# A change to a kernel

A Trainium2 kernel in Tile. Each change is traced through the code before it is run; then its result is given, and at the end why.

## The inputs

From the reference program:

~~~python
D_MODEL = 1024
BATCH = 1
SEQ = 2048
DEPTH = 1
DEC_BATCH = 8
DEC_SEQ = 4
PAST_LEN = 16384
PAGE_SIZE = 128
MIX_WIDTH = D_MODEL
DN_WIDTH = MIX_WIDTH // 2
DN_HEADS = 4
DN_HEAD_DIM = DN_WIDTH // DN_HEADS
GLA_WIDTH = MIX_WIDTH - DN_WIDTH
GLA_HEADS = 4
GLA_HEAD_DIM = GLA_WIDTH // GLA_HEADS
GLA_GATE_RANK = 16
GLA_GATE_NORM = 16.0
CONV_WIDTH = 4
DN_CHUNK = 64
GLA_CHUNK = 16
D_FF = 4 * D_MODEL
EPS = 1e-6
IN_SIZES = (3 * DN_WIDTH, DN_WIDTH, DN_HEADS, DN_HEADS, GLA_WIDTH, GLA_WIDTH, GLA_WIDTH, GLA_WIDTH, GLA_GATE_RANK)
IN_COLS = 3 * DN_WIDTH + DN_WIDTH + 2 * DN_HEADS + 4 * GLA_WIDTH + GLA_GATE_RANK
kernel_name = "hymba_gdn_gla_adaln_step"
_drawn_inputs = setup_inputs
def setup_inputs(seed: int = 0) -> dict:
    key = jax.random.key(seed)
    ks = jax.random.split(key, 24)
    nrm = jax.random.normal
    dt = jnp.exp(jax.random.uniform(ks[10], (DEPTH, DN_HEADS)) * (math.log(0.1) - math.log(0.001)) + math.log(0.001))
    return {
        "x_prompt": nrm(ks[0], (BATCH, SEQ, D_MODEL), jnp.float32),
        "x_sample": nrm(ks[1], (DEC_BATCH, DEC_SEQ, D_MODEL), jnp.float32),
        "state_dn_conv": nrm(ks[2], (DEPTH, DEC_BATCH, CONV_WIDTH - 1, 3 * DN_WIDTH), jnp.float32),
        "state_dn": 0.5 * nrm(ks[3], (DEPTH, DEC_BATCH, DN_HEADS, DN_HEAD_DIM, DN_HEAD_DIM), jnp.float32),
        "state_gla": 0.5 * nrm(ks[4], (DEPTH, DEC_BATCH, GLA_HEADS, GLA_HEAD_DIM, GLA_HEAD_DIM), jnp.float32),
        "c_prompt": nrm(ks[5], (BATCH, D_MODEL), jnp.float32),
        "c_sample": nrm(ks[6], (DEC_BATCH, D_MODEL), jnp.float32),
        "w_ada": 0.5 * D_MODEL ** -0.5 * nrm(ks[7], (DEPTH, D_MODEL, 6 * D_MODEL), jnp.float32),
        "b_ada": 0.01 * nrm(ks[8], (DEPTH, 6 * D_MODEL), jnp.float32),
        "w_norm1": 1.0 + 0.02 * nrm(ks[9], (DEPTH, D_MODEL), jnp.float32),
        "w_in": D_MODEL ** -0.5 * nrm(ks[11], (DEPTH, D_MODEL, IN_COLS), jnp.float32),
        "w_conv": CONV_WIDTH ** -0.5 * nrm(ks[12], (DEPTH, CONV_WIDTH, 3 * DN_WIDTH), jnp.float32),
        "dn_a_log": jnp.log(jax.random.uniform(ks[13], (DEPTH, DN_HEADS), jnp.float32, 1.0, 16.0)),
        "dn_dt_bias": dt + jnp.log(-jnp.expm1(-dt)),
        "w_dn_norm": 1.0 + 0.02 * nrm(ks[14], (DEPTH, DN_HEAD_DIM), jnp.float32),
        "w_gla_g2": GLA_GATE_RANK ** -0.5 * nrm(ks[15], (DEPTH, GLA_GATE_RANK, GLA_WIDTH), jnp.float32),
        "b_gla_g": 0.1 * nrm(ks[16], (DEPTH, GLA_WIDTH), jnp.float32),
        "w_gla_norm": 1.0 + 0.02 * nrm(ks[17], (DEPTH, GLA_HEAD_DIM), jnp.float32),
        "w_o": MIX_WIDTH ** -0.5 * nrm(ks[18], (DEPTH, MIX_WIDTH, D_MODEL), jnp.float32),
        "w_norm2": 1.0 + 0.02 * nrm(ks[19], (DEPTH, D_MODEL), jnp.float32),
        "w_up": D_MODEL ** -0.5 * nrm(ks[20], (DEPTH, D_MODEL, D_FF), jnp.float32),
        "w_down": D_FF ** -0.5 * nrm(ks[21], (DEPTH, D_FF, D_MODEL), jnp.float32),
        "w_norm_f": 1.0 + 0.02 * nrm(ks[22], (D_MODEL,), jnp.float32),
    }
def setup_inputs(seed=0):
    import zlib
    import numpy as np
    out = dict(_drawn_inputs(seed))
    spreads = {}
    factors = {'w_dn_norm': 8.0, 'w_gla_norm': 8.0, 'w_norm2': 6.025, 'w_norm_f': 2.813}
    for name, (base, spread) in spreads.items():
        noise = np.random.default_rng([zlib.crc32(name.encode()), seed]).standard_normal(out[name].shape)
        drawn = base * np.exp(spread * noise) if base else spread * noise
        out[name] = __import__('jax').numpy.asarray(drawn.astype(out[name].dtype))
    for name, factor in factors.items():
        out[name] = (out[name] * factor).astype(out[name].dtype)
    return out
~~~

## The kernel

This version passes the check below. Parts that the changes do not touch are left out, as marked.

~~~python
from contextlib import ExitStack
import numpy as np
import concourse.bass as bass
import concourse.tile as tile
from concourse import mybir
from concourse._compat import with_exitstack
F32 = mybir.dt.float32
F32R = mybir.dt.float32r
BF16 = mybir.dt.bfloat16
I32 = mybir.dt.int32
AF = mybir.ActivationFunctionType
ALU = mybir.AluOpType
ADD, SUB, MUL, MAX, MIN = ALU.add, ALU.subtract, ALU.mult, ALU.max, ALU.min
P = 128
D = 1024
NG = 4
# ... lines 17 to 19 left out
OFF = [32, 0, 0, 0]
# ... lines 21 to 24 left out
def _consts():
    i = np.arange(P)
    f = {}
    f["ident"] = np.eye(P)
# ... lines 29 to 54 left out
    def pack(d, at):
        o = 0
        for k, v in d.items():
            at[k] = (o, v.shape[1])
            o += v.shape[1]
# ... lines 60 to 63 left out
def tile_trunk(ctx: ExitStack, tc: tile.TileContext, a: dict):
    nc = tc.nc
    V, S, G, T, Y = nc.vector, nc.scalar, nc.gpsimd, nc.tensor, nc.sync
# ... lines 67 to 69 left out
    pp = ctx.enter_context(tc.tile_pool(name="pp", bufs=1, space=bass.MemoryType.PSUM))
    def gps():
        return pp.tile([P, 512], F32, name="gps", bufs=2)
    def mps():
        return pp.tile([P, 512], F32, name="mps", bufs=3)
    def cps():
        return pp.tile([P, 512], F32, name="cps", bufs=3)
    hp = ctx.enter_context(tc.tile_pool(name="hp", bufs=4))
    stage = ctx.enter_context(ExitStack())
    mp = stage.enter_context(tc.tile_pool(name="mp", bufs=1))
    sp = stage.enter_context(tc.tile_pool(name="sp", bufs=2))
    S.preload_act_table_set("natural_log_exp_and_others")
    cf = const.tile([P, CF.shape[1]], F32, name="cf")
    Y.dma_start(out=cf, in_=a["cf"])
    cb = const.tile([P, CB.shape[1]], BF16, name="cb")
# ... lines 85 to 91 left out
    ident, ones, triu = c32("ident"), c32("ones"), c32("triu")
# ... lines 93 to 96 left out
    def load(name, shape):
        t = const.tile(shape, F32, name=name)
        Y.dma_start(out=t, in_=a[name])
        return t
    cT = sp.tile([P, 512], F32, name="on", bufs=1)[:, 0:256].rearrange("p (k c) -> p k c", k=8)
    Y.dma_start(out=cT, in_=a["cT"])
# ... lines 103 to 106 left out
    whn = load("w_hn", [P, 2])
    bg = load("b_gla", [P, 4])
    cst = load("st_conv", [P, 12, 8, 3])
    def sigm(x):
        V.tensor_scalar(out=x, in0=x, scalar1=1e18, scalar2=None, op0=MIN)
        S.activation(out=x, in_=x, func=AF.Ln, bias=1.0)
        S.activation(out=x, in_=x, func=AF.Exp, scale=-1.0)
    cs = const.tile([P, 8, 32], F32, name="cs")
    S.activation(out=cs, in_=cT, func=AF.Exp, scale=-1.0)
# ... lines 116 to 118 left out
    def ada(cb, wt):
        ps = cps()
        for hf in range(2):
            w = wt[hf]
            Y.dma_start(out=w, in_=a["w_ada"][hf * 512:hf * 512 + 512, cb * 512:cb * 512 + 512].rearrange("(k p) c -> p k c", p=P))
# ... lines 124 to 127 left out
        pt = cps()
        for j in range(4):
            T.matmul(pt[:, 32 * j:32 * j + 32], lhsT=ms[:, j * P:(j + 1) * P], rhs=c32("id32"), start=True, stop=True)
        V.tensor_tensor(out=modT[:, 4 * cb:4 * cb + 4, :], in0=pt[:, 0:128].rearrange("p (j r) -> p j r", j=4)[:, :, 0:9],
                        in1=bada[:, 4 * cb:4 * cb + 4].unsqueeze(2).broadcast_to([P, 4, 9]), op=ADD)
    def mid_tiles():
        return [mp.tile([P, 4, 512], F32, name=t) for t in ("vt", "Um")]
# ... lines 135 to 137 left out
    def split(src, n=1024, nk=8):
        raw = wp.tile([P, 1088], F32, name="raw")
        Y.dma_start(out=raw[:, 0:n], in_=src)
        hi = wp.tile([P, 1088], F32R, name="wh")[:, 0:n]
        lo = wp.tile([P, 1088], F32R, name="wl")[:, 0:n]
        S.copy(out=hi, in_=raw[:, 0:n])
# ... lines 144 to 151 left out
    def proj(g, blk, h):
        w = split(a["w_in"][blk])
        out = []
        for c0, c1 in BLK[g]:
            ps = gps()
            prod(ps[:, 0:c1 - c0], w, (lambda k: h[0][:, k, c0:c1], lambda k: h[1][:, k, c0:c1]), range(8), range(8))
            out.append((ps[:, 0:c1 - c0], c0, c1))
        return out
    def sq_add(acc, k, x, eng=V):
        n = acc.shape[-1]
# ... lines 162 to 167 left out
    def sq_end(g, acc):
        tg = TG[g]
        rb = sp.tile([P, 544], F32, name="cv")
        for c0, c1 in BLK[g]:
            ps = mps()[:, 0:c1 - c0]
# ... lines 173 to 175 left out
        S.activation(out=r, in_=v, func=AF.Ln)
        S.activation(out=r, in_=r, func=AF.Exp, scale=-0.5)
# ... lines 178 to 183 left out
    def prep_h(g):
        off, tg = OFF[g], TG[g]
        hi = hp.tile([P, 8, 544], F32R, name="hb")
        lo = hp.tile([P, 8, 544], F32R, name="hb")
        wt = None
        xq = mid_tiles()
        for q in range(2):
            Y.dma_start(out=xq[q], in_=a["xT0"][:, 4 * q:4 * q + 4, 32:544] if g == 0 else a["xT"][g - 1, :, 4 * q:4 * q + 4, :])
        acc = sp.tile([P, 544], F32, name="cv")
        if g == 0:
            xs = sp.tile([P, 512], F32, name="t2", bufs=3)[:, 0:256].rearrange("p (k t) -> p k t", k=8)
            Y.dma_start(out=xs, in_=a["xT0"][:, :, 0:32])
# ... lines 196 to 202 left out
        if g == 0:
            wt = [hp.tile([P, 8, 544], F32, name="hb").rearrange("p k t -> p (k t)") for _ in range(2)]
# ... lines 205 to 230 left out
    def ts_tiles(g):
        v = mp.tile([P, 4, 256], F32, name="v", bufs=2)
        sm = sp.tile([P, 4, 16], F32, name="gsm")
        vs = sms = None
        if g == 0:
            vs = sp.tile([32, 256], F32, name="vs")
            sms = sp.tile([32, 16], F32, name="gsms")
        return v, sm, vs, sms
    def proj_ts(g, which, h, dst, q):
        nsm = 8 if which == 0 else 16
        nco = 256 + nsm
        v, sm, vs, sms = dst
        wh, wl = split(a["w_ts%d" % which][q], 4 * nco, 4)
        for n in ([-1] if g == 0 else []) + list(range(4)):
            ps = gps()[:, 0:nco]
            c0 = 0 if n < 0 else OFF[g] + n * P
            for kk in range(4):
                for i, (hh, w) in enumerate(((0, wh), (0, wl), (1, wh))):
                    T.matmul(ps, lhsT=h[hh][:, 4 * q + kk, c0:c0 + P], rhs=w[:, kk, :],
                             start=(kk == 0 and i == 0), stop=(kk == 3 and i == 2))
            vd, sd = (vs, sms[:, 0:nsm]) if n < 0 else (v[:, n, :], sm[:, n, 0:nsm])
            pv, pd = (ps[0:32, 0:256], ps[0:32, 256:nco]) if n < 0 else (ps[:, 0:256], ps[:, 256:nco])
            if q == 0:
                S.copy(out=vd, in_=pv)
                V.tensor_copy(out=sd, in_=pd)
# ... lines 256 to 261 stand in the diff
    def gate(g, ct, h, blk):
        for ps, c0, c1 in proj(g, blk, h):
            e = sp.tile([P, 512], F32, name="e", bufs=3)[:, 0:c1 - c0]
            S.activation(out=e, in_=ps, func=AF.Exp, scale=-1.0)
            sigm(e)
            V.tensor_tensor(out=e, in0=ps, in1=e, op=MUL)
# ... lines 268 to 281 stand in the diff
            S.activation(out=j[0:r], in_=src[:, n, :], func=AF.Square, accum_out=acc[:, n:n + 1])
    def rsq(dst, src, mul, add, r):
        n = src.shape[-1]
        t = sp.tile([P, 8], F32, name="rsqt")
        V.tensor_scalar(out=t[0:r, 0:n], in0=src, scalar1=mul, scalar2=add, op0=MUL, op1=ADD)
        G.tensor_tensor(out=dst, in0=t[0:r, 0:n], in1=mhalf[0:r, 0:n], op=ALU.pow)
    Sg = [None] * 4
    Sd = [None] * 4
    g2s = const.tile([P, 512], F32R, name="g2s")
    wg2 = sp.tile([P, 512], F32, name="oc", bufs=1)[0:16]
    Y.dma_start(out=wg2, in_=a["w_g2"])
# ... lines 293 to 298 left out
    def gate_rank(g, sm, sms):
        off = OFF[g]
        todo = [(sm, 4, P, off)] + ([(sms, 1, 32, 0)] if g == 0 else [])
        for src, nt, r, c in todo:
            ps = mps()
            for n in range(nt):
                T.transpose(out=ps[0:16, n * r:(n + 1) * r], in_=src[:, n, :] if nt == 4 else src, identity=ident[0:r, 0:r])
            w = nt * r
            S.copy(out=ggT[0:16, c:c + w], in_=ps[0:16, 0:w])
            S.copy(out=ggT[64:80, c:c + w], in_=ps[0:16, 0:w])
            V.tensor_tensor(out=ggT[32:48, c:c + w], in0=ps[0:16, 0:w], in1=ggT[0:16, c:c + w].bitcast(F32), op=SUB)
    B3 = "p (b s) -> p b s"
    N4 = "p (n s) -> p n s"
    def gla_pre(g, hd):
        off, tg = OFF[g], TG[g]
        B = sp.tile([P, 544], F32, name="gB", bufs=1)
        for c0, c1 in BLK[g]:
            ps = mps()[:, 0:c1 - c0]
            T.matmul(ps, lhsT=g2s[:, hd * P:(hd + 1) * P], rhs=ggT[:, c0:c1], start=True, stop=True)
            e = sp.tile([P, 512], F32, name="e", bufs=3)[:, 0:c1 - c0]
            S.activation(out=e, in_=ps, func=AF.Abs, bias=bg[:, hd:hd + 1])
            S.activation(out=e, in_=e, func=AF.Exp, scale=-1.0)
            S.activation(out=e, in_=e, func=AF.Ln, bias=1.0)
            V.tensor_scalar(out=B[:, c0:c1], in0=ps, scalar1=bg[:, hd:hd + 1], scalar2=0.0, op0=ADD, op1=MIN)
            G.tensor_tensor(out=B[:, c0:c1], in0=B[:, c0:c1], in1=e, op=SUB)
        V.tensor_tensor_scan(out=B[:, 0:tg], data0=cbf("reset")[:, 32 - off:32 - off + tg], data1=B[:, 0:tg],
                             initial=0.0, op0=MUL, op1=ADD)
        Bp = B[:, off:tg]
        Bb = Bp.rearrange(B3, s=32)
        Bm = Bb[:, :, 15]
        Bl = Bp.rearrange(N4, s=P)[:, :, 127]
        arg = sp.tile([P, 512], F32, name="e", bufs=3)
        V.tensor_tensor(out=arg.rearrange(B3, s=32), in0=Bb, in1=Bm.unsqueeze(2).broadcast_to([P, 16, 32]), op=SUB)
        Kd = sp.tile([P, 512], F32, name="gK")
        S.activation(out=Kd, in_=arg, func=AF.Exp, scale=-1.0 / 16)
        Qm = sp.tile([P, 512], F32, name="gQ")
        S.activation(out=Qm, in_=arg, func=AF.Exp, scale=1.0 / 16)
        ex = sp.tile([P, 4, 6], F32, name="ex")
        el = sp.tile([P, 16], F32, name="el")
        eq = sp.tile([P, 16], F32, name="eq")
        eb = sp.tile([P, 4], F32, name="eb")
        Bm4 = Bm.rearrange("p (n i) -> p n i", i=4)
        o = 0
        for I in range(1, 4):
            V.tensor_tensor(out=ex[:, :, o:o + I], in0=Bm4[:, :, I:I + 1].broadcast_to([P, 4, I]), in1=Bm4[:, :, 0:I], op=SUB)
            o += I
        V.tensor_tensor(out=el.rearrange("p (n i) -> p n i", i=4), in0=Bl.unsqueeze(2).broadcast_to([P, 4, 4]), in1=Bm4, op=SUB)
        S.activation(out=ex, in_=ex, func=AF.Exp, scale=1.0 / 16)
        S.activation(out=el, in_=el, func=AF.Exp, scale=1.0 / 16)
        S.activation(out=eq, in_=Bm, func=AF.Exp, scale=1.0 / 16)
        S.activation(out=eb, in_=Bl, func=AF.Exp, scale=1.0 / 16)
        kqs = None
        if g == 0:
# ... lines 352 to 373 stand in the diff
        lq = mp.tile([P, 2, 512], F32, name="NL", bufs=2)
        kl, qd = lq[:, 0], lq[:, 1]
        V.tensor_tensor(out=kl.rearrange(B3, s=32), in0=Kd.rearrange(B3, s=32),
                        in1=el.unsqueeze(2).broadcast_to([P, 16, 32]), op=MUL)
        V.tensor_tensor(out=qd.rearrange(B3, s=32), in0=Qm.rearrange(B3, s=32),
                        in1=eq.unsqueeze(2).broadcast_to([P, 16, 32]), op=MUL)
        ko = sp.tile([P, 4, 6, 32], F32, name="ko", bufs=1)
        K4 = Kd.rearrange("p (n j s) -> p n j s", j=4, s=32)
        o = 0
        for I in range(1, 4):
# ... lines 384 to 386 left out
        K3 = Kd.rearrange(N4, s=P)
        Q3 = Qm.rearrange(N4, s=P)
        ps = mps()
        for n in range(4):
            T.transpose(out=ps[:, n * P:(n + 1) * P], in_=kl[:, n * P:(n + 1) * P], identity=ident)
        kd = sp.tile([P, 4, P], F32, name="gkd", bufs=1)
        S.copy(out=kd, in_=ps.rearrange(N4, s=P))
        at = sp.tile([P, 4, P], F32, name="gat", bufs=1)
        G.memset(at, 0.0)
        pa = mps().rearrange(N4, s=P)
        for I in range(4):
# ... lines 398 to 402 left out
        for I in range(1, 4):
# ... lines 404 to 407 left out
        for I in range(4):
            i0, i1 = 32 * I, 32 * I + 32
            V.copy_predicated(out=at[0:i1, :, i0:i1], mask=tmask[0:i1, i0:i1].unsqueeze(1).broadcast_to([i1, 4, 32]),
                              data=pa[0:i1, :, i0:i1])
        po = mps().rearrange(N4, s=P)
        hh = hd % 2
        for n in range(4):
            vv = v[:, n, hh * P:(hh + 1) * P]
            St = Sg[hd]
            if St is not None:
                T.matmul(po[:, n, :], lhsT=qd[:, n * P:(n + 1) * P], rhs=St, start=True, stop=False)
            T.matmul(po[:, n, :], lhsT=at[:, n, :], rhs=vv, start=(St is None), stop=True)
            pS = mps()[:, 0:P]
# ... lines 421 to 431 left out
        if g == 0:
            tasks.append(lambda: gla_sample(hd, kqs, kqs[:, 2], vs[:, hh * P:(hh + 1) * P]))
        if g == NG - 1:
            Y.dma_start(out=a["o_gla_p"][hd], in_=Sg[hd])
    def sample_tile(hd):
        t = mp.tile([P, 16, P], F32, name=("vt", "Um")[hd % 2])
        return t[:, 0:8], t[0:32, 8:16]
    def state_update(hd, S0, km, kd, u, dec, out_ap):
# ... lines 440 to 442 left out
        for q in range(2):
            ps = cps().rearrange(N4, s=P)
# ... lines 445 to 447 left out
        Y.dma_start(out=out_ap, in_=S0)
    def gla_sample(hd, kqs, Bs, vv):
        b4 = "p (b s) -> p b s"
        qs = sp.tile([P, 32], F32, name="qs", bufs=1)
        ks = sp.tile([P, 32], F32, name="ks", bufs=1)
        S.activation(out=qs, in_=Bs, func=AF.Exp, scale=1.0 / 16)
        S.activation(out=ks, in_=Bs, func=AF.Exp, scale=-1.0 / 16)
        V.scalar_tensor_tensor(out=qs, in0=qs, scalar=SCALE, in1=kqs[:, 1], op0=MUL, op1=MUL)
        V.tensor_tensor(out=ks, in0=ks, in1=kqs[:, 0], op=MUL)
        db = sp.tile([P, 8], F32, name="dbs", bufs=1)
        kl = sp.tile([P, 32], F32, name="kls", bufs=1)
        B4 = Bs.rearrange(b4, s=4)
        V.tensor_tensor(out=kl.rearrange(b4, s=4), in0=B4[:, :, 3:4].broadcast_to([P, 8, 4]), in1=B4, op=SUB)
        S.activation(out=kl, in_=kl, func=AF.Exp, scale=1.0 / 16)
        V.tensor_tensor(out=kl, in0=kl, in1=kqs[:, 0], op=MUL)
        S.activation(out=db, in_=B4[:, :, 3], func=AF.Exp, scale=1.0 / 16)
        S0, km = sample_tile(hd)
        Y.dma_start(out=S0, in_=a["st_gla"][:, hd])
        ps = cps()
# ... lines 467 to 470 left out
        ps = cps()
        T.matmul(ps[0:32, 0:32], lhsT=ks, rhs=qs, start=True, stop=True)
        T.transpose(out=ps[0:32, P:2 * P], in_=kl, identity=ident)
        at = sp.tile([32, 32], F32, name="ats", bufs=1)
        V.tensor_tensor(out=at, in0=ps[0:32, 0:32], in1=c32("tri_s")[0:32], op=MUL)
# ... lines 476 to 478 left out
        T.matmul(po, lhsT=at, rhs=vv, start=True, stop=False)
        T.matmul(po, lhsT=oi, rhs=ident, start=False, stop=True)
# ... lines 481 to 487 left out
    S.activation(out=negA, in_=dnp[:, 0:4], func=AF.Exp)
# ... lines 489 to 492 left out
    def dn_gates(src, r, nt, gd, be):
        x = sp.tile([P, 4, 4], F32, name="gx")[0:r, :, 0:nt]
        e = sp.tile([P, 4, 4], F32, name="ge")[0:r, :, 0:nt]
        av = src[:, :, 0:4].rearrange("p n h -> p h n")
        bv = src[:, :, 4:8].rearrange("p n h -> p h n")
        V.tensor_tensor(out=x, in0=av, in1=dnp[0:r, 4:8].unsqueeze(2).broadcast_to([r, 4, nt]), op=ADD)
        S.activation(out=e, in_=x, func=AF.Abs)
        S.activation(out=e, in_=e, func=AF.Exp, scale=-1.0)
        S.activation(out=e, in_=e, func=AF.Ln, bias=1.0)
        V.scalar_tensor_tensor(out=e, in0=x, scalar=0.0, in1=e, op0=MAX, op1=ADD)
        V.tensor_tensor(out=gd, in0=e, in1=negA[0:r].unsqueeze(2).broadcast_to([r, 4, nt]), op=MUL)
# ... lines 504 to 511 stand in the diff
        g2 = gd.rearrange("p h n -> p (h n)")
        ps = mps()
        T.matmul(ps[:, 0:16], lhsT=triu, rhs=g2, start=True, stop=True)
        pl = mps()
        T.matmul(pl[:, 0:16], lhsT=ones, rhs=g2, start=True, stop=True)
        pr_ = mps()
        T.matmul(pr_[0:16, 0:P], lhsT=g2, rhs=triu, start=True, stop=True)
        eG = sp.tile([P, 16], F32, name="eG")
# ... lines 520 to 522 left out
        S.activation(out=eG, in_=ps[:, 0:16], func=AF.Exp)
        S.activation(out=eL, in_=pl[:, 0:16], func=AF.Exp)
        V.tensor_copy(out=Gc, in_=ps[:, 0:16])
        V.tensor_tensor(out=kc, in0=pl[:, 0:16], in1=Gc, op=SUB)
        S.activation(out=kc, in_=kc, func=AF.Exp)
# ... lines 528 to 536 left out
        if g == 0:
            gs = sp.tile([32, 4], F32, name="gs", bufs=1)
            bs = sp.tile([32, 4], F32, name="bs", bufs=1)
            dn_gates(sms.unsqueeze(1), 32, 1, gs.unsqueeze(2), bs.unsqueeze(2))
            ps = mps()
# ... lines 542 to 546 left out
            pl = mps()
# ... lines 548 to 557 left out
            pb = mps()
# ... lines 559 to 562 left out
            eGb = sp.tile([P, 4, 32], F32, name="eGbs", bufs=1)
            S.activation(out=eGb, in_=pb[:, 0:128].rearrange("p (h t) -> p h t", h=4), func=AF.Exp)
            Da = sp.tile([32, 4, 32], F32, name="Das", bufs=1)
            Db = sp.tile([32, 4, 32], F32, name="Dbs", bufs=1)
            for hd in range(4):
                for dst, mk in ((Da, "mas"), (Db, "mbs")):
                    V.scalar_tensor_tensor(out=dst[:, hd], in0=pb[0:32, hd * 32:hd * 32 + 32], scalar=Gs[:, hd:hd + 1],
                                           in1=c32(mk)[0:32], op0=SUB, op1=ADD)
            S.activation(out=Da, in_=Da, func=AF.Exp)
# ... lines 572 to 578 stand in the diff
        off, tg = OFF[g], TG[g]
        raw = sp.tile([P, 515], F32, name="craw", bufs=1)
        xs = None
        for ps, c0, c1 in blocks:
            if c0 < off:
                xs = sp.tile([P, 8, 7], F32, name="xs")
                S.copy(out=xs[:, :, 3:7], in_=ps[:, 0:32].rearrange("p (b t) -> p b t", t=4))
                S.copy(out=raw[:, 3:3 + c1 - off], in_=ps[:, off:c1])
            else:
                S.copy(out=raw[:, 3 + c0 - off:3 + c1 - off], in_=ps)
        if g == 0:
            G.memset(raw[:, 0:3], 0.0)
        else:
            G.tensor_copy(out=raw[:, 0:3], in_=halo[0][:, ct, :])
        G.tensor_copy(out=halo[1][:, ct, :], in_=raw[:, 512:515])
        cp = dst[:, off:tg]
        V.tensor_scalar(out=cp, in0=raw[:, 0:512], scalar1=wconv[:, ct, 0:1], scalar2=None, op0=MUL)
        for i in range(1, 4):
            V.scalar_tensor_tensor(out=cp, in0=raw[:, i:i + 512], scalar=wconv[:, ct, i:i + 1], in1=cp, op0=MUL, op1=ADD)
        if g == 0:
            V.tensor_copy(out=xs[:, :, 0:3], in_=cst[:, ct])
            V.tensor_copy(out=cso[:, ct], in_=xs[:, :, 4:7])
            c4 = dst[:, 0:32].rearrange("p (b t) -> p b t", t=4)
            V.tensor_scalar(out=c4, in0=xs[:, :, 0:4], scalar1=wconv[:, ct, 0:1], scalar2=None, op0=MUL)
            for i in range(1, 4):
                V.scalar_tensor_tensor(out=c4, in0=xs[:, :, i:i + 4], scalar=wconv[:, ct, i:i + 1], in1=c4, op0=MUL, op1=ADD)
        e = sp.tile([P, 544], F32, name="ce", bufs=1)
        S.activation(out=e[:, 0:tg], in_=dst[:, 0:tg], func=AF.Exp, scale=-1.0)
        sigm(e[:, 0:tg])
        V.tensor_tensor(out=dst[:, 0:tg], in0=dst[:, 0:tg], in1=e[:, 0:tg], op=MUL)
    def bc4(x, hd, n=P):
        return x[:, hd * 4:hd * 4 + 4].unsqueeze(2).broadcast_to([P, 4, n])
    def decay_mat(hd, gm, mk):
        ps = mps()
        T.matmul(ps, lhsT=onesb[0:96], rhs=gm[0:96], start=True, stop=False)
        T.matmul(ps, lhsT=G3n[0:96], rhs=sel[0:96, hd].unsqueeze(2).broadcast_to([96, 4, P]), start=False, stop=False)
        T.matmul(ps, lhsT=identb, rhs=cbf(mk).unsqueeze(1).broadcast_to([P, 4, P]), start=False, stop=True)
        e = sp.tile([P, 512], F32, name="e", bufs=3)
        S.activation(out=e, in_=ps, func=AF.Exp, scale=1.0 if mk == "ma" else -1.0)
        return e.rearrange(N4, s=P)
    def dn_gm(hd):
        gm = sp.tile([P, 4, P], BF16, name="gm", bufs=1)
# ... lines 621 to 630 stand in the diff
        for n in range(4):
            T.transpose(out=ps[:, n * P:(n + 1) * P], in_=kT[:, off + n * P:off + (n + 1) * P], identity=ident)
        pv = ps.rearrange(N4, s=P)
        s4 = slice(hd * 4, hd * 4 + 4)
        if g == 0:
            V.tensor_copy(out=d["qv"][:, hd, 2], in_=kT[:, 0:32])
        row_sumsq(pv, P, 4, d["sk"][:, s4])
        V.tensor_tensor(out=d["kd"][:, hd], in0=pv, in1=bc4(d["kc"], hd), op=MUL)
        rsq(d["rk"][:, s4], d["sk"][:, s4], 1.0, EPS, P)
        V.tensor_tensor(out=d["c1"][:, s4], in0=d["be"][:, s4], in1=d["rk"][:, s4], op=MUL)
        V.scalar_tensor_tensor(out=d["nc"][:, s4], in0=d["c1"][:, s4], scalar=-1.0, in1=d["rk"][:, s4], op0=MUL, op1=MUL)
        V.tensor_tensor(out=d["c2"][:, s4], in0=d["nc"][:, s4], in1=d["eG"][:, s4], op=MUL)
        V.tensor_tensor(out=ex, in0=ex, in1=bc4(d["nc"], hd), op=MUL)
        pk = mps().rearrange(N4, s=P)
        for n in range(4):
            cc = slice(off + n * P, off + (n + 1) * P)
            T.matmul(pk[:, n, :], lhsT=kT[:, cc], rhs=kT[:, cc], start=True, stop=True)
        V.tensor_tensor(out=d["NL"][hd // 2][:, (hd % 2) * 4:(hd % 2) * 4 + 4, :], in0=pk, in1=ex, op=MUL)
    def dn_inverse(d):
        scr = dp.tile([16, 4, 32, 32], F32, name="scr")
        for pr in range(2):
            for b in range(4):
                Y.dma_start(out=scr[8 * pr:8 * pr + 8, b].rearrange("m i j -> i m j"),
                            in_=d["NL"][pr][32 * b:32 * b + 32, :, 32 * b:32 * b + 32])
        Lb = mp.tile([P, 4, 4, P], F32, name="vt")[0:64, 0:2].rearrange("p a b (c j) -> p (a b c) j", j=32)
        Y.dma_start(out=Lb, in_=scr.rearrange("m b i j -> (m b) i j"))
        Tb = mp.tile([P, 4, 4, P], F32, name="Um")[0:64, 0:2].rearrange("p a b (c j) -> p (a b c) j", j=32)
# ... lines 658 to 666 left out
        Y.dma_start(out=scr2.rearrange("m b i j -> (m b) i j"), in_=Tb)
        Um_ = mp.tile([P, 4, 4, P], F32, name="Um")
        d["Um"] = Um_
        for hd in range(4):
            Tm = sp.tile([P, 4, P], F32, name="t2", bufs=3)
            G.memset(Tm, 0.0)
            for b in range(4):
                Y.dma_start(out=Tm[32 * b:32 * b + 32, :, 32 * b:32 * b + 32],
# ... lines 675 to 682 left out
            S.copy(out=yt, in_=ps.rearrange(N4, s=P))
            p1 = cps().rearrange(N4, s=P)
            p2 = cps().rearrange(N4, s=P)
# ... lines 686 to 688 left out
            for q in (0, 64):
                V.tensor_copy(out=Tm[q + 32:q + 64, :, q:q + 32], in_=p1[q + 32:q + 64, :, q:q + 32])
                V.tensor_copy(out=Um[q:q + 32, :, q + 32:q + 64], in_=p2[q:q + 32, :, q + 32:q + 64])
            ps = cps().rearrange(N4, s=P)
            for n in range(4):
                T.matmul(ps[0:64, n, 0:64], lhsT=NL[64:128, n, 0:64], rhs=Um[64:128, n, 64:128], start=True, stop=True)
            yt = sp.tile([P, 4, P], F32, name="t2", bufs=3)
            S.copy(out=yt[0:64, :, 0:64], in_=ps[0:64, :, 0:64])
            ps = cps().rearrange(N4, s=P)
# ... lines 698 to 708 stand in the diff
        ps = mps()
        T.matmul(ps, lhsT=onesb[0:96], rhs=gm[0:96], start=True, stop=True)
        qd = d["qd"][:, hd]
        S.activation(out=qd, in_=ps, func=AF.Exp)
        V.tensor_tensor(out=qd, in0=qd, in1=qT[:, off:tg], op=MUL)
        pq = mps().rearrange(N4, s=P)
        for n in range(4):
            cc = slice(off + n * P, off + (n + 1) * P)
            T.matmul(pq[:, n, :], lhsT=kT[:, cc], rhs=qT[:, cc], start=True, stop=True)
        V.tensor_tensor(out=d["at"][:, hd], in0=pq, in1=ex, op=MUL)
        ps = mps()
        for n in range(4):
            T.transpose(out=ps[:, n * P:(n + 1) * P], in_=qT[:, off + n * P:off + (n + 1) * P], identity=ident)
        row_sumsq(ps.rearrange(N4, s=P), P, 4, d["sq"][:, s4])
# ... lines 723 to 732 stand in the diff
        V.tensor_tensor(out=d["vt"][:, hd], in0=ps.rearrange(N4, s=P), in1=bc4(d["c1"], hd), op=MUL)
        if g == 0:
            V.tensor_copy(out=d["qv"][:, hd, 1], in_=vT[:, 0:32])
    def dn_chain(g, d):
        off = OFF[g]
        eL, c2, s2 = d["eL"], d["c2"], d["s2"]
        for n in range(4):
            po = cps().rearrange(N4, s=P)
            c0 = off + n * P
            for hd in range(4):
# ... lines 743 to 745 left out
                if St is not None:
                    ps = cps()[:, 0:P]
                    T.matmul(ps, lhsT=d["kT"][:, hd, cc], rhs=St, start=True, stop=True)
                    r = sp.tile([P, P], F32, name="rr", bufs=3)
                    V.scalar_tensor_tensor(out=r, in0=ps, scalar=c2[:, i:i + 1], in1=d["vt"][:, hd, n, :], op0=MUL, op1=ADD)
# ... lines 751 to 754 left out
                u = sp.tile([P, P], F32, name="uu", bufs=3)
                S.copy(out=u, in_=ps)
                ps = cps()[:, 0:P]
                T.matmul(ps, lhsT=d["kd"][:, hd, n, :], rhs=u, start=True, stop=True)
                T.matmul(po[:, hd, :], lhsT=d["at"][:, hd, n, :], rhs=u, start=True, stop=(St is None))
                if St is not None:
                    T.matmul(po[:, hd, :], lhsT=d["qd"][:, hd, n * P:(n + 1) * P], rhs=St, start=False, stop=True)
                if St is None:
                    Sd[hd] = const.tile([P, P], F32, name="Sd%d" % hd)
# ... lines 764 to 769 stand in the diff
            sl = s2.rearrange("p (h n) -> p h n", n=4)[:, :, n]
            V.tensor_tensor(out=so, in0=so, in1=sl, op=MUL)
            V.tensor_tensor(out=so, in0=so, in1=sl, op=MUL)
            rsq(ro, so, 1.0 / P, EPS, P)
            V.tensor_tensor(out=ro, in0=ro, in1=sl, op=MUL)
            head_out(po, P, ro, oscr[0:4, :, GC[g] + c0:GC[g] + c0 + P].rearrange("c p t -> p c t"), 0, cps)
        if g == NG - 1:
            for hd in range(4):
                Y.dma_start(out=a["o_dn_p"][hd], in_=Sd[hd])
    def dn_sample(hd, kT, qT, vT, d):
# ... lines 780 to 782 left out
        Y.dma_start(out=S0, in_=a["st_dn"][:, hd])
        ps = cps()
        for i, x in enumerate((kT, qT, vT)):
            T.transpose(out=ps[0:32, i * P:(i + 1) * P], in_=x, identity=ident)
        kqv = ps.rearrange(N4, s=P)
# ... lines 788 to 800 left out
        kq = sp.tile([P, 8, 2, 4], F32, name="kqs", bufs=1)
        V.tensor_copy(out=kq[:, :, 0, :], in_=kT.rearrange("p (b t) -> p b t", t=4))
        V.tensor_tensor(out=kq[:, :, 1, :], in0=qT.rearrange("p (b t) -> p b t", t=4),
                        in1=d["eGb"][:, hd].rearrange("p (b t) -> p b t", t=4), op=MUL)
        ps = cps()
# ... lines 806 to 809 left out
        ps = cps()
        T.transpose(out=ps[0:32, 0:P], in_=kqS[:, 0], identity=ident)
        T.matmul(ps[0:32, P:P + 32], lhsT=kT, rhs=kT, start=True, stop=True)
        T.matmul(ps[0:32, P + 32:P + 64], lhsT=kT, rhs=qT, start=True, stop=True)
        r = t32("rrs")
# ... lines 815 to 817 left out
        at = t32("ats", 32)
        V.tensor_tensor(out=at, in0=ps[0:32, P + 32:P + 64], in1=d["Da"][:, hd], op=MUL)
        NT = t32("NTs", 32)
        V.transpose(out=NT, in_=N)
        ps = cps()
# ... lines 823 to 827 left out
        ps = cps()
# ... lines 829 to 832 left out
        T.matmul(po, lhsT=at, rhs=u, start=True, stop=False)
        T.matmul(po, lhsT=kqS[:, 1], rhs=ident, start=False, stop=True)
# ... lines 835 to 842 left out
    def prep_o(g, to, tz):
        tg = TG[g]
        hi = hp.tile([P, 8, 544], F32R, name="hb")
        lo = hp.tile([P, 8, 544], F32R, name="hb")
        for k in range(8):
            o = sp.tile([P, 544], F32, name=to)
            z = sp.tile([P, 544], F32, name=tz)
            Y.dma_start(out=o[:, 0:tg], in_=oscr[k, :, GC[g]:GC[g] + tg])
            Y.dma_start(out=z[:, 0:tg], in_=zscr[k, :, GC[g]:GC[g] + tg])
            V.tensor_tensor(out=o[:, 0:tg], in0=o[:, 0:tg], in1=z[:, 0:tg], op=MUL)
            S.copy(out=hi[:, k, 0:tg], in_=o[:, 0:tg])
            V.tensor_tensor(out=lo[:, k, 0:tg], in0=o[:, 0:tg], in1=hi[:, k, 0:tg].bitcast(F32), op=SUB)
        return hi, lo
    tasks = []
# ... lines 857 to 915 stand in the diff
    mp = ctx.enter_context(tc.tile_pool(name="mp2", bufs=1))
    sp = ctx.enter_context(tc.tile_pool(name="sp2", bufs=2))
    turn = [0]
    def bps():
        turn[0] += 1
        return gps() if turn[0] % 5 in (0, 2) else cps()
    UX, UA = ["x%d" % i for i in range(8)], ["a%d" % i for i in range(8)]
    def gated_add(out, ps, gv, x, c0, c1, off):
# ... lines 924 to 931 left out
    def out_proj(g, oh, ol, xk):
        tg = TG[g]
        acc = sp.tile([P, 544], F32, name="cv")
        for k in range(8):
            w = split(a["w_o"][k])
            xr = sp.tile([P, 544], F32, name="xr")
            Y.dma_start(out=xr[:, 0:tg], in_=a["xT0"][:, k, :] if g == 0 else a["xT"][g - 1, :, k, :])
            for c0, c1 in BLK[g]:
                ps = bps()[:, 0:c1 - c0]
                prod(ps, w, (lambda q: oh[:, q, c0:c1], lambda q: ol[:, q, c0:c1]), range(8), range(8))
                gated_add(xk(k), ps, 16 + k, xr, c0, c1, OFF[g])
            sq_add(acc[:, 0:tg], k, xk(k))
        return acc
    def norm2(g, acc, xk):
        off, tg = OFF[g], TG[g]
        rb = sq_end(g, acc)
        hi = hp.tile([P, 8, 544], F32R, name="hb")
        lo = hp.tile([P, 8, 544], F32R, name="hb")
# ... lines 950 to 967 left out
        for c0, c1 in BLK[g]:
# ... lines 969 to 976 left out
    def down(w, g, ah, dd, k, xk):
        for c0, c1 in BLK[g]:
# ... lines 979 to 981 left out
            gated_add(xk(k), ps, 40 + k, xk(k), c0, c1, OFF[g])
    o_next = [h, None]
    for half in range(2):
# ... lines 985 to 987 left out
        if half == 0:
            o_next[1] = prep_o(1, "xo", "zo")
        hh = []
        for i, g in enumerate(gs):
            acc = out_proj(g, *o_next[i], xs[i])
            hh.append(norm2(g, acc, xs[i]))
# ... lines 994 to 1006 left out
        if half == 0:
            o_next = [prep_o(2, "xo", "zo"), prep_o(3, "xo", "zo")]
        for i, g in enumerate(gs):
            tg = TG[g]
            acc = sp.tile([P, 544], F32, name="cv")
# ... lines 1012 to 1018 left out
            for k in range(8):
                t = xs[i](k)
                V.scalar_tensor_tensor(out=t, in0=t, scalar=wn[:, 2, k:k + 1], in1=rb[:, 0:tg], op0=MUL, op1=MUL)
                Y.dma_start(out=a["o_y"][k, :, GC[g]:GC[g] + tg], in_=t)
def _blocks(w):
    k, n = w.shape
    return np.ascontiguousarray(w.reshape(k // P, P, n // P, P).transpose(2, 1, 0, 3)).reshape(n // P, P, (k // P) * P)
def _layout(x):
# ... lines 1027 to 1039 left out
    for pr in range(2):
        for base in (gk, gq, gr):
            cols += [base + P * (2 * pr), base + P * (2 * pr + 1)]
    for pr in range(2):
        for base in (k, q, v, z):
            cols += [base + P * (2 * pr), base + P * (2 * pr + 1)]
# ... lines 1046 to 1048 left out
    for i, t in enumerate((t0, t1)):
        f["w_ts%d" % i] = t.reshape(2, 4, P, t.shape[1]).transpose(0, 2, 1, 3).reshape(2, P, -1)
# ... lines 1051 to 1064 left out
_OUTS = {"o_y": (8, P, 2080), "o_conv_p": (P, 12, 3), "o_dn_p": (4, P, P), "o_gla_p": (4, P, P),
         "o_conv_s": (P, 12, 8, 3), "o_dn_s": (4, P, 8, P), "o_gla_s": (4, P, 8, P)}
def _outputs(r):
# ... lines 1068 to 1071 left out
    cs = r["o_conv_s"].transpose(2, 3, 1, 0).reshape(1, 8, 3, 1536)
# ... lines 1073 to 1075 left out
def kernel(**inputs):
# ... lines 1077 to 1081 left out
    for name, arr in arrays.items():
        aps[name] = nc.dram_tensor(name, arr.shape, mybir.dt.from_np(arr.dtype), kind="ExternalInput").ap()
    for name, shape in _OUTS.items():
        aps[name] = nc.dram_tensor(name, shape, F32, kind="ExternalOutput").ap()
# ... lines 1086 to 1089 left out
~~~

## The check

Each version is built for the chip and then run in the instruction-level simulator with its race detector on. The run must end, and the outputs must be finite and agree with the reference within bounds. A version can fail by a data race, a semaphore race, a deadlock, NaN or inf, wrong values, a read of memory that it has not written, or a refusal by the build. The simulator fills memory that was never written with NaN and refuses most reads of bytes that still belong to an earlier tile. Tile gives a tile its slot at its first write; tiles of one tag take their slots in the order in which the code first writes them, while other ready work may be reordered; a deadlock over slots is found when the kernel is built.

## Change 1, to the kernel above

~~~diff
--- before.py
+++ after.py
@@ -256,6 +256,21 @@
             else:
                 V.tensor_tensor(out=vd, in0=vd, in1=pv, op=ADD)
                 V.tensor_tensor(out=sd, in0=sd, in1=pd, op=ADD)
+    post, late = [], []
+    def flush():
+        now = late[:]
+        late.clear()
+        for f in now:
+            f()
+    def step(gemm, after=None):
+        now = post[:]
+        post.clear()
+        gemm()
+        flush()
+        for f in now:
+            f()
+        if after:
+            post.append(after)
     oscr = dp.tile([8, P, 2080], F32, name="oscr", bufs=1)
     zscr = dp.tile([8, P, 2080], F32, name="zscr", bufs=1)
     GC = [0, 544, 1056, 1568]
@@ -268,14 +283,17 @@
             Y.dma_start(out=zscr[ct, :, GC[g] + c0:GC[g] + c1], in_=e)
     def head_out(pso, r, sc, dst, dn, alloc=None):
         nt = sc.shape[-1]
-        on = sp.tile([P, 4, P], F32, name="on", bufs=1)
+        small = r < P
+        on = sp.tile([32, 1, P], F32, name="rrs", bufs=1) if small else sp.tile([P, 4, P], F32, name="on", bufs=1)
         V.tensor_tensor(out=on[0:r, 0:nt], in0=pso, in1=sc.unsqueeze(2).broadcast_to([r, nt, P]), op=MUL)
-        pt = (alloc or mps)()
-        for n in range(nt):
-            T.transpose(out=pt[:, n * r:(n + 1) * r], in_=on[0:r, n, :], identity=ident[0:r, 0:r])
-        oc = sp.tile([P, 512], F32, name="oc", bufs=1)[:, 0:nt * r]
-        S.activation(out=oc, in_=pt[:, 0:nt * r], func=AF.Copy, scale=whn[:, dn:dn + 1])
-        Y.dma_start(out=dst, in_=oc if len(dst.shape) == 2 else oc.rearrange(N4, s=r))
+        def rest():
+            pt = (alloc or mps)()
+            for n in range(nt):
+                T.transpose(out=pt[:, n * r:(n + 1) * r], in_=on[0:r, n, :], identity=ident[0:r, 0:r])
+            oc = sp.tile([P, 32], F32, name="ocs", bufs=1) if small else sp.tile([P, 512], F32, name="oc", bufs=1)
+            S.activation(out=oc[:, 0:nt * r], in_=pt[:, 0:nt * r], func=AF.Copy, scale=whn[:, dn:dn + 1])
+            Y.dma_start(out=dst, in_=oc if len(dst.shape) == 2 else oc.rearrange(N4, s=r))
+        late.append(rest)
     def row_sumsq(src, r, nt, acc):
         j = sp.tile([P, P], BF16, name="junk")
         for n in range(nt):
@@ -352,22 +370,21 @@
             kqs = sp.tile([P, 3, 32], F32, name="gkq", bufs=4)
             V.tensor_copy(out=kqs[:, 2], in_=B[:, 0:32])
         return Kd, Qm, ex, el, eq, eb, kqs
-    def gla_proj(g, hd, h, pre):
-        off = OFF[g]
-        Kd, Qm, kqs = pre[0], pre[1], pre[6]
-        base = (hd // 2) * 6 + hd % 2
-        for ps, c0, c1 in proj(g, base, h):
+    def gla_k(g, hd, h, pre):
+        off, Kd, kqs = OFF[g], pre[0], pre[6]
+        for ps, c0, c1 in proj(g, (hd // 2) * 6 + hd % 2, h):
             l = max(c0, off)
             V.tensor_tensor(out=Kd[:, l - off:c1 - off], in0=Kd[:, l - off:c1 - off], in1=ps[:, l - c0:], op=MUL)
             if c0 < off:
                 S.copy(out=kqs[:, 0], in_=ps[:, 0:32])
-        for ps, c0, c1 in proj(g, base + 2, h):
+    def gla_q(g, hd, h, pre):
+        off, Qm, kqs = OFF[g], pre[1], pre[6]
+        for ps, c0, c1 in proj(g, (hd // 2) * 6 + 2 + hd % 2, h):
             l = max(c0, off)
             V.scalar_tensor_tensor(out=Qm[:, l - off:c1 - off], in0=ps[:, l - c0:], scalar=SCALE,
                                    in1=Qm[:, l - off:c1 - off], op0=MUL, op1=MUL)
             if c0 < off:
                 S.copy(out=kqs[:, 1], in_=ps[:, 0:32])
-        gate(g, 4 + hd, h, base + 4)
     def gla_mix(g, hd, pre, v, vs):
         off = OFF[g]
         Kd, Qm, ex, el, eq, eb, kqs = pre
@@ -504,8 +521,7 @@
         S.activation(out=be, in_=bv, func=AF.Exp, scale=-1.0)
         V.tensor_scalar(out=be, in0=be, scalar1=1.0, scalar2=None, op0=ADD)
         V.reciprocal(out=be, in_=be)
-    def dn_decay(g, sm, sms):
-        d = {}
+    def dn_decay(g, d, sm, sms):
         gd = sp.tile([P, 4, 4], F32, name="gd")
         be = sp.tile([P, 4, 4], F32, name="be")
         dn_gates(sm, P, 4, gd, be)
@@ -572,7 +588,6 @@
             S.activation(out=Db, in_=Db, func=AF.Exp, scale=-1.0)
             d.update(bs=bs, eGs=eGs, kcs=kcs, eLs=eLs, eGb=eGb, Da=Da, Db=Db)
             d["qv"] = sp.tile([P, 4, 3, 32], F32, name="qvs", bufs=1)
-        return d
     halo = [None, None]
     cso = const.tile([P, 12, 8, 3], F32, name="cso")
     def conv(g, ct, blocks, dst):
@@ -621,10 +636,11 @@
         G.tensor_tensor(out=gm[0:96], in0=sel[0:96, hd].unsqueeze(2).broadcast_to([96, 4, P]),
                         in1=G3[0:96].unsqueeze(1).broadcast_to([96, 4, P]), op=MUL)
         return gm
-    def dn_k(g, hd, h, d):
+    def dn_kproj(g, hd, h, d):
+        conv(g, 4 + hd, proj(g, 12 + (hd // 2) * 8 + hd % 2, h), d["kT"][:, hd])
+    def dn_k(g, hd, d):
         off, tg = OFF[g], TG[g]
         kT = d["kT"][:, hd]
-        conv(g, 4 + hd, proj(g, 12 + (hd // 2) * 8 + hd % 2, h), kT)
         gm = dn_gm(hd)
         ex = decay_mat(hd, gm, "mb")
         ps = mps()
@@ -698,11 +714,12 @@
             for n in range(4):
                 T.matmul(ps[0:64, n, 0:64], lhsT=Tm[0:64, n, 0:64], rhs=yt[0:64, n, 0:64], start=True, stop=True)
             V.tensor_copy(out=Um[0:64, :, 64:128], in_=ps[0:64, :, 0:64])
-    def dn_q(g, hd, h, d):
+    def dn_qproj(g, hd, h, d):
+        d["qT", hd] = sp.tile([P, 544], F32, name="cv")
+        conv(g, hd, proj(g, 12 + (hd // 2) * 8 + 2 + hd % 2, h), d["qT", hd])
+    def dn_q(g, hd, d):
         off, tg = OFF[g], TG[g]
-        kT = d["kT"][:, hd]
-        qT = sp.tile([P, 544], F32, name="cv")
-        conv(g, hd, proj(g, 12 + (hd // 2) * 8 + 2 + hd % 2, h), qT)
+        kT, qT = d["kT"][:, hd], d["qT", hd]
         s4 = slice(hd * 4, hd * 4 + 4)
         gm = dn_gm(hd)
         ex = decay_mat(hd, gm, "ma")
@@ -723,10 +740,12 @@
         rsq(d["s2"][:, s4], d["sq"][:, s4], 1.0 / SCALE ** 2, EPS / SCALE ** 2, P)
         if g == 0:
             V.tensor_copy(out=d["qv"][:, hd, 0], in_=qT[:, 0:32])
-    def dn_v(g, hd, h, d):
+    def dn_vproj(g, hd, h, d):
+        d["vT", hd] = sp.tile([P, 544], F32, name="cv")
+        conv(g, 8 + hd, proj(g, 12 + (hd // 2) * 8 + 4 + hd % 2, h), d["vT", hd])
+    def dn_v(g, hd, d):
         off, tg = OFF[g], TG[g]
-        vT = sp.tile([P, 544], F32, name="cv")
-        conv(g, 8 + hd, proj(g, 12 + (hd // 2) * 8 + 4 + hd % 2, h), vT)
+        vT = d["vT", hd]
         ps = mps()
         for n in range(4):
             T.transpose(out=ps[:, n * P:(n + 1) * P], in_=vT[:, off + n * P:off + (n + 1) * P], identity=ident)
@@ -764,6 +783,7 @@
                     V.tensor_copy(out=Sd[hd], in_=ps)
                 else:
                     V.scalar_tensor_tensor(out=St, in0=St, scalar=eL[:, i:i + 1], in1=ps, op0=MUL, op1=ADD)
+            flush()
             so = sp.tile([P, 4], F32, name="so")
             ro = sp.tile([P, 4], F32, name="ro")
             row_sumsq(po, P, 4, so)
@@ -857,59 +877,79 @@
     def task():
         if tasks:
             tasks.pop(0)()
-    h = prep_h(0)
-    for g in range(NG):
+    nxt = [prep_h(0)]
+    ts_all = {}
+    def group(g):
+        h = nxt[0]
+        d, pre = {}, {}
         ts = [ts_tiles(g) for _ in range(2 if g == 0 else 1)]
-        for q in range(2):
-            for i in range(len(ts)):
-                proj_ts(g, i, h, ts[i], q)
-        d = dn_decay(g, ts[0][1], ts[0][3])
+        def ts_first():
+            for q in range(2):
+                for i in range(len(ts)):
+                    proj_ts(g, i, h, ts[i], q)
+        def ts_second():
+            if g:
+                ts.append(ts_tiles(g))
+                for q in range(2):
+                    proj_ts(g, 1, h, ts[1], q)
+        def decays():
+            dn_decay(g, d, ts[0][1], ts[0][3])
+        def first_pre():
+            gate_rank(g, ts[1][1], ts[1][3])
+            pre[0] = gla_pre(g, 0)
+        def keys(hd):
+            dn_k(g, hd, d)
+            if g:
+                task()
+        def next_pre(hd):
+            if hd < 3:
+                pre[hd + 1] = gla_pre(g, hd + 1)
+        def mix(hd):
+            gla_mix(g, hd, pre[hd], ts[hd // 2][0], ts[hd // 2][2])
+            if hd == 1:
+                nxt[0] = prep_h(g + 1) if g < NG - 1 else prep_o(0, "cv", "cv")
+            task()
+        step(ts_first, decays)
         t = hp.tile([P, 8, 544], F32, name="hb").rearrange("p k t -> p (k t)")
         d["kT"] = t[:, 0:2176].rearrange("p (h t) -> p h t", h=4)
         d["kd"] = t[:, 2176:4224].rearrange("p (h n t) -> p h n t", h=4, n=4)
         d["NL"] = [mp.tile([P, 8, P], F32, name="NL", bufs=2) for _ in range(2)]
-        halo = [halo[-1], sp.tile([P, 12, 3], F32, name="halo")]
+        halo[:] = [halo[-1], sp.tile([P, 12, 3], F32, name="halo")]
         for hd in range(4):
-            dn_k(g, hd, h, d)
-            if g:
-                task()
-        dn_inverse(d)
-        t = hp.tile([P, 8, 544], F32, name="hb").rearrange("p k t -> p (k t)")
-        d["qd"] = t[:, 0:2048].rearrange("p (h t) -> p h t", h=4)
-        d["at"] = t[:, 2048:4096].rearrange("p (h n t) -> p h n t", h=4, n=4)
+            step(lambda: dn_kproj(g, hd, h, d), lambda hd=hd: keys(hd))
         for hd in range(4):
-            dn_q(g, hd, h, d)
+            step(lambda: dn_qproj(g, hd, h, d), lambda hd=hd: dn_q(g, hd, d))
+            if hd == 0:
+                dn_inverse(d)
+                t = hp.tile([P, 8, 544], F32, name="hb").rearrange("p k t -> p (k t)")
+                d["qd"] = t[:, 0:2048].rearrange("p (h t) -> p h t", h=4)
+                d["at"] = t[:, 2048:4096].rearrange("p (h n t) -> p h n t", h=4, n=4)
         for hd in range(4):
-            gate(g, hd, h, 12 + (hd // 2) * 8 + 6 + hd % 2)
+            step(lambda: gate(g, hd, h, 12 + (hd // 2) * 8 + 6 + hd % 2))
+        step(ts_second, first_pre)
         d["vt"] = mp.tile([P, 4, 4, P], F32, name="vt")
         for hd in range(4):
-            dn_v(g, hd, h, d)
-        dn_chain(g, d)
-        if g == 0:
-            Y.dma_start(out=a["o_conv_s"], in_=cso)
-            d0 = d
-            for hd in range(4):
-                tasks.append(lambda hd=hd: dn_sample(hd, d0["qv"][:, hd, 2], d0["qv"][:, hd, 0], d0["qv"][:, hd, 1], d0))
-        if g:
-            ts.append(ts_tiles(g))
-            for q in range(2):
-                proj_ts(g, 1, h, ts[1], q)
-        gate_rank(g, ts[1][1], ts[1][3])
-        pre = gla_pre(g, 0)
+            step(lambda: dn_vproj(g, hd, h, d), lambda hd=hd: dn_v(g, hd, d))
         for hd in range(4):
-            gla_proj(g, hd, h, pre)
-            nxt_pre = gla_pre(g, hd + 1) if hd < 3 else None
-            gla_mix(g, hd, pre, ts[hd // 2][0], ts[hd // 2][2])
-            pre = nxt_pre
-            if hd == 1:
-                nxt = prep_h(g + 1) if g < NG - 1 else prep_o(0, "cv", "cv")
-            task()
-        h = nxt
+            step(lambda: gla_k(g, hd, h, pre[hd]))
+            if hd == 0:
+                dn_chain(g, d)
+                if g == 0:
+                    Y.dma_start(out=a["o_conv_s"], in_=cso)
+                    for i in range(4):
+                        tasks.append(lambda i=i: dn_sample(i, d["qv"][:, i, 2], d["qv"][:, i, 0], d["qv"][:, i, 1], d))
+            step(lambda: gla_q(g, hd, h, pre[hd]), lambda hd=hd: next_pre(hd))
+            step(lambda: gate(g, 4 + hd, h, (hd // 2) * 6 + 4 + hd % 2), lambda hd=hd: mix(hd))
         if g == 0:
             for blk in range(4, 12):
                 tasks.append(lambda blk=blk: ada(blk, mid_tiles()))
+    for g in range(NG):
+        group(g)
+    step(lambda: None)
+    h = nxt[0]
     while tasks:
         task()
+    step(lambda: None)
     mod_scale(a2, 32, 1, 0, 8)
     Y.dma_start(out=a["o_conv_p"], in_=halo[1])
     stage.close()
~~~

### Trace

1. Hunks in order.
 - `post`, `late`, `flush`, `step`: Python queues that set emission order.
 - `head_out`: tag `rrs` or `on` for the scaled heads; the transpose, `ocs`/`oc` and the store move into `rest`.
 - `gla_proj` splits into `gla_k` and `gla_q`; the gate moves out.
 - `dn_decay` fills a passed `d`.
 - `dn_k`, `dn_q`, `dn_v` split into projection and remainder; `qT`, `vT` live in `d`, tag `cv`.
 - `dn_chain` gains `flush()`.
 - The driver becomes `group(g)`: tags `hb`, `vt`, `Um`, `NL`, `v`, `gsm`, `halo`, `gK`, `gQ`.

2. Semantics of `step`. It copies `post`, emits `gemm()`, then `flush()`, then the old posts, then queues the new one. A post thus lands after the next step's matmuls, and a `rest` made by a post lands in the following step's flush. No hand-written waits exist; Tile orders every tile access, so emission order is what matters.

3. Does an `on` tile (bufs=1) meet a second first write before its `rest` is emitted? In `dn_chain`, n=0 flushes nothing, then `head_out` queues rest0; n=1 flushes rest0, then writes `on` again; n=3 leaves rest3. `step(gla_q 0)` flushes rest3. `mix(0)` runs in `step(gla_k 1)` after that flush and writes `on`; `step(gla_q 1)` flushes it before `mix(1)` in `step(gla_k 2)`. `mix(3)` runs in the next group's `step(ts_first)`, flushed in `step(dn_kproj 0)`. Every printed reuse follows its `rest`. The early `cT` under `on` is dead by then.

4. Small heads use `rrs`. A `mix` may write `on` and then run a sample whose `head_out` is small; `on` is still pending, which is why a different tag matters. Could two `rrs` tiles overlap? In `dn_sample`, `r = t32("rrs")` is used before the output matmuls, and the small `on` follows; its readers on lines 815 to 832 are left out, but the result goes through `u` before `po`. The next sample must come after the flush. Each step runs at most one task-bearing post, and `flush()` precedes it, so the sequence is rest, then next `rrs`. Shape `[32, 1, P]` is 512 bytes, accessed as `on[0:32, 0:1]`; in bounds.

5. Task order. Group 0 queues dn0 to dn3 after `dn_chain`. `mix(0)` adds gla0 and pops dn0; `mix(1)` adds gla1 and pops dn1; `mix(2)` adds gla2 and pops dn2. The eight `ada` tasks join, then `mix(3)`, inside group 1's first step, adds gla3 and pops dn3. Twelve remain: gla0, gla1, gla2, ada4 to ada11, gla3. Group 1 `keys` pops gla0, gla1, gla2, ada4; its mixes pop ada5 to ada8, the last in group 2's first step; group 2 `keys` pops ada9, ada10, ada11, gla3. All end before group 3, so `prep_o(0)` in `mix(1)` of group 3 reads `oscr` sample columns already emitted, gla3's `rest` included. The second trailing `step` flushes the last `rest` before `stage.close()`.

6. dn3 runs in group 1: are its inputs still held? `decays` of group 1 is queued by `step(ts_first, decays)` only after `mix(3)` has run, and the printed sample tiles (`qvs`, `eGbs`, `Das`) are made only under `if g == 0`. The lambda holds group 0's own `d`, a local of that call. Held.

7. Tag `cv`, bufs=2. `dn_qproj(1)` writes the second `qT`, then `dn_q(0)` reads the first; `dn_qproj(2)` then reuses that slot. `dn_q(3)` runs in the first gate step, before `dn_vproj(0)`. `dn_v(3)` runs in `step(gla_k 0)`. Then `prep_h` in `mix(1)` needs two `cv` tiles and finds both finished. At most two are live.

8. Tag `hb`, bufs=4: `h` takes two, `kT`/`kd` one, `qd`/`at` one. The next `prep_h` is emitted in `mix(1)`, after `dn_chain`, the last reader of the latter two. `h` of group g is last read by `gate` for hd=3; the next `kT` is first written in `step(dn_kproj 0)` after that. No cycle.

9. `vt`, `Um`, `NL`. `keys(3)` runs in `step(dn_qproj 0)`, and `dn_inverse(d)` follows that call, so all four `NL` quarters precede their read and all key-time tasks precede the inverse's `vt` and `Um`. The next tasks follow `dn_chain`. `lq` under `NL` comes in `gla_mix`, after the inverse; the previous `mix(3)` comes before `keys(0)`. Lifetimes do not interleave.

10. `v` and `gsm`, bufs=2: group 1's first `v` replaces group 0's first, last read by `mix(1)`; its second is written in `ts_second`, after group 0's `mix(3)`. `gK`/`gQ`: `next_pre(1)` follows `mix(0)`, leaving two live. `ggT` is rewritten by `first_pre` after the old group's last `gla_pre`.

11. Names and closures. `halo[:] =` mutates the list `conv` closes over; plain assignment inside `group` would have hidden it. `pre[0]` is set in `step(dn_vproj 0)`, before `gla_k(0)`; `next_pre(hd)` runs in the gate step before `gla_k(hd+1)`. In the `step` calls of `group`, bare `hd` lambdas run at once; queued ones bind `hd=hd`. `d["qv"]` is set by `decays` in `step(dn_kproj 0)`, before `keys(0)`. `oc` now passes whole: `[P, 512]` matches nt*r = 512 and `[P, 32]` matches 32.

12. PSUM. At the new flush `po` holds one of three `cps` slots, `pt` takes one more, and its reader is emitted directly after the transposes; `po` is then read and released. Scalar reads `pt` only and writes SBUF. SBUF growth is the 128-byte `ocs`; the total cannot be formed.

13. A remaining question: lines 124 to 127 of `ada`, which hold the `ms` tile's tag, are left out. An `ada` in a `mix` runs with `on` pending, so a tile under `on` there would have to wait for `rest`; nothing printed shows one, and the verdict cannot rest on it.

14. Weighing: no fault is found in printed lines. The riskiest new access is the delayed read of `on` in `rest`, closed by `flush()` standing before the posts in `step` and before `row_sumsq` in `dn_chain`. The forecast is a pass, with slot deadlock through an unprinted tag as the main residual.

Verdict before the run: it passes the check (chance of passing: 77 in 100).

### Result

The version passed the check.

## Why change 1 passed

A near version deadlocked:

~~~text
DeadlockException: Deadlock detected!
Tile kqs_3710 (needed by I-3711, InstTensorCopy from kernel.py::815) is waiting for a slot of tag 'kqs' (without tag= or offset=, a tile's tag is its name) of pool 'sp' (bufs=1); all of that tag's slots are held by kqs_3229.
Tile Um_3618 (needed by I-3620, InstDMACopy from kernel.py::191) is waiting for a slot of tag 'Um' (without tag= or offset=, a tile's tag is its name) of pool 'mp' (bufs=1); all of that tag's slots are held by Um_1334.
[cut]
~~~

From that version to this one:

~~~diff
--- before.py
+++ after.py
@@ -258,10 +258,15 @@
                 V.tensor_tensor(out=sd, in0=sd, in1=pd, op=ADD)
     post, late = [], []
+    def flush():
+        now = late[:]
+        late.clear()
+        for f in now:
+            f()
     def step(gemm, after=None):
-        was, now = late[:], post[:]
-        late.clear()
+        now = post[:]
         post.clear()
         gemm()
-        for f in was + now:
+        flush()
+        for f in now:
             f()
         if after:
@@ -279,5 +284,6 @@
     def head_out(pso, r, sc, dst, dn, alloc=None):
         nt = sc.shape[-1]
-        on = sp.tile([P, 4, P], F32, name="on", bufs=1)
+        small = r < P
+        on = sp.tile([32, 1, P], F32, name="rrs", bufs=1) if small else sp.tile([P, 4, P], F32, name="on", bufs=1)
         V.tensor_tensor(out=on[0:r, 0:nt], in0=pso, in1=sc.unsqueeze(2).broadcast_to([r, nt, P]), op=MUL)
         def rest():
@@ -285,6 +291,6 @@
             for n in range(nt):
                 T.transpose(out=pt[:, n * r:(n + 1) * r], in_=on[0:r, n, :], identity=ident[0:r, 0:r])
-            oc = sp.tile([P, 512], F32, name="oc", bufs=1)[:, 0:nt * r]
-            S.activation(out=oc, in_=pt[:, 0:nt * r], func=AF.Copy, scale=whn[:, dn:dn + 1])
+            oc = sp.tile([P, 32], F32, name="ocs", bufs=1) if small else sp.tile([P, 512], F32, name="oc", bufs=1)
+            S.activation(out=oc[:, 0:nt * r], in_=pt[:, 0:nt * r], func=AF.Copy, scale=whn[:, dn:dn + 1])
             Y.dma_start(out=dst, in_=oc if len(dst.shape) == 2 else oc.rearrange(N4, s=r))
         late.append(rest)
@@ -778,4 +784,5 @@
                 else:
                     V.scalar_tensor_tensor(out=St, in0=St, scalar=eL[:, i:i + 1], in1=ps, op0=MUL, op1=ADD)
+            flush()
             so = sp.tile([P, 4], F32, name="so")
             ro = sp.tile([P, 4], F32, name="ro")
~~~

Delaying `rest` is the fragile point. `on` has `bufs=1`, and its slot frees only after the transposes in `rest`. The reported rule: tiles of one tag get slots in the code's order of first writes, and Tile finds slot cycles at build. The original kernel ran `head_out` whole, so no second `on` came before the transposes of the first.

In the passing version `flush()` in `dn_chain` stands before `row_sumsq(po, P, 4, so)`. Trip n=1 therefore emits rest0 before its own `head_out` writes `on`. In `step`, `flush()` precedes the posts. Sample heads use `rrs`, so a `mix` with a pending `on` can still pop a sample.

The near version had no `flush()` in the chain and used `on` for every head. Four chain trips asked for `on` before any of their `rest` calls was emitted. The later `po` tiles would hold `cps` slots while waiting for `on`, and rest0 needs a `cps` slot behind them: a cycle. A `mix` followed by a sample repeats the double use.

The shown message names `kqs_3710` behind `kqs_3229` and `Um_3618` behind `Um_1334`, not `on`, and is cut. These are likely downstream holders: a sample unable to finish, and the inverse's `Um` awaiting the chain.

On a chip. No chip run of this version is shown, and a pass in the simulator leaves that open.

The trace in hindsight. Step 3 decided it: n=1 flushes rest0 before the second `on`, n=3 leaves rest3, and `step(gla_q 0)` flushes that before `mix(0)`. Step 4 explains the separate `rrs`. The task recount holds: twelve remain after dn3, eight go in group 1's `keys` and mixes, four in group 2's `keys`. Step 4 leaned on unprinted lines for `u` and the other `rrs` readers, and step 13 left the tag of `ms` open; the pass shows that neither makes a cycle in this build. The cycle through `cps` that makes the missing chain flush fatal was not spelled out in the trace.

To carry over. When a change defers the reader of a `bufs=1` tile, check that each deferred reader is emitted before the next first write of that tag, inside loops and in posts that run two users, and before the PSUM slots it needs are taken by work waiting on that tile.
